# A change to a kernel

A Trainium2 kernel in raw Bass. Each change is traced through the code before it is run; then its result is given, and at the end why.

## The inputs

From the reference program:

~~~python
D_MODEL = 1024
BATCH = 1
SEQ = 256
DEPTH = 1
GRID_W = 64
CTX_LEN = 256
N_MIXERS = 2
A_HEADS = 4
A_DK = 128
A_DV = 256
N_DIR = 2
CHUNK = 64
D_FF = 2816
EPS = 1e-6
A_PROJ = 2 * A_HEADS * A_DK + A_HEADS * A_DV + D_MODEL + 2 * N_DIR * A_HEADS
N_A = sum(1 for i in range(DEPTH) if i % N_MIXERS == 0)
N_B = DEPTH - N_A
DEPTH_2 = 2
N_A_LAYERS = DEPTH_2 // 2
N_B_LAYERS = DEPTH_2 - N_A_LAYERS
N_SUBLAYERS = 3
GLA_HEADS = 4
GLA_DK = D_MODEL // 2 // GLA_HEADS
GLA_DV = D_MODEL // GLA_HEADS
GLA_GATE_RANK = 16
GLA_TAU = 16.0
GLA_CHUNK = 64
MLA_HEADS = 8
QK_NOPE = 128
QK_ROPE = 64
V_HEAD = 128
KV_LORA = 256
Q_LORA = 384
ROPE_THETA = 10000.0
Q_BLOCK = 128
MAX_POS_OFFSET = 1024
_drawn_inputs = setup_inputs
def setup_inputs(seed=0):
    out = dict(first_inputs(seed))
    for name, value in second_inputs(seed + 1).items():
        if name != "x":
            out[name + "_2"] = value
    return out
def setup_inputs(seed=0):
    import zlib
    import numpy as np
    out = dict(_drawn_inputs(seed))
    spreads = {}
    factors = {'g_ffn': 3.145,
     'a_head_gain': 5.197,
     'f_b_conv': 8.0,
     'kv_cond_b_2': 8.0,
     'mla_g_q_2': 3.983}
    for name, (base, spread) in spreads.items():
        noise = np.random.default_rng([zlib.crc32(name.encode()), seed]).standard_normal(out[name].shape)
        drawn = base * np.exp(spread * noise) if base else spread * noise
        out[name] = __import__('jax').numpy.asarray(drawn.astype(out[name].dtype))
    for name, factor in factors.items():
        out[name] = (out[name] * factor).astype(out[name].dtype)
    return out
~~~

## The kernel

This version passes the check below. Parts that the changes do not touch are left out, as marked.

~~~python
import concourse.bass as bass
from concourse import mybir
from contextlib import ExitStack
import numpy as np
D, SEQ, FF = 1024, 256, 2816
P = 128
DT = D // P
FT = FF // P
HEADS, DK, DV, CHUNK = 4, 128, 256, 64
MLA_HEADS, ROPE, Q_LORA = 8, 64, 384
EPS = 1e-6
TILES = 16
CW = TILES * P
FFN_CHUNKS = FT + FT // 2
C_LSTM = DT
C_FFN = [25, 58, 108, 141, 186]
# ... lines 17 to 19 left out
N_CHUNKS = C_FFN[-1] + FFN_CHUNKS
# ... lines 21 to 26 left out
FIRST_MODS = 16
# ... lines 28 to 30 left out
STAGES = ["lstm", "f0", "f1", "gla", "f2", "f3", "mla", "f4"]
NEXT = dict(zip(STAGES, ["f0", "f1", "gla", "f2", "f3", "mla", "f4", None]))
# ... lines 33 to 54 left out
def build(nc, w_stream, m_stream, w_gup, xT, ctxT, c_cols, c_row, c2_row, cols_d, const_d,
# ... lines 56 to 58 left out
    LN_EXP = "natural_log_exp_and_others"
    ctx = ExitStack()
    with ctx:
# ... lines 62 to 72 left out
        mring = sb("mring", [P, 2, D])
        X = sb("X", [P, 2, D])
# ... lines 75 to 77 left out
        cb = sb("cb", [P, D])
# ... lines 79 to 106 left out
        mrow = at("mrow", 4, [4, FIRST_MODS * P])
# ... lines 108 to 111 left out
        gfin = at("gfin", 0, [P, D])
        GU = at("GU", 0, [P, 2, 2, SEQ])
        XN = at("XN", 4, [P, D])
# ... lines 115 to 131 left out
        GV = at("GV", 24, [P, 2, D])
# ... lines 133 to 140 left out
        VM = at("VM", 8, [P, 2, D])
# ... lines 142 to 163 left out
        banks = ctx.enter_context(nc.psum_tensor("bank", [P, 8, 512], f32))
        bank = [banks[:, b] for b in range(8)]
# ... lines 166 to 175 left out
        s_hi, s_lo, s_pe = sem("chunk_rounded"), sem("chunk_rest"), sem("chunk_used")
# ... lines 177 to 182 left out
        units, units_ahead = [0], {}
# ... lines 184 to 193 left out
        def act_split(act, c):
# ... lines 195 to 197 left out
            if c >= HI_SLOTS:
                act.wait_ge(s_pe, c - HI_SLOTS + 1)
            nc.scalar.activation(w_hi(c, 0, CW), raw[:, c % RAW_SLOTS], ACT.Copy).then_inc(s_hi, 1)
        def dve_split(dve, c):
            if c >= N_CHUNKS:
                return
            units_ahead[c] = units[0]
            dve.wait_ge(s_hi, c + 1)
            nc.vector.tensor_tensor(w_lo(c, 0, CW), raw[:, c % RAW_SLOTS], w_hi(c, 0, CW).bitcast(f32),
                                    ALU.subtract).then_inc(s_lo, 1)
# ... lines 208 to 231 left out
        def pe_pair(pe, c, bk, hi=hhi, lo=hlo, last=True, wait=None, between=None):
# ... lines 233 to 240 left out
            if last:
                ins.then_inc(s_pe, 1)
        def pe_first_chunks(pe, u0, parts):
            for k in range(DT):
                pe.wait_ge(s_h, u0 + k + 1)
                for c, b, tiles in parts:
# ... lines 247 to 249 left out
                    if k == DT - 1:
                        ins.then_inc(s_pe, 1)
        def pe_wide(pe, c, k0, outs, his, los):
# ... lines 253 to 257 left out
            ins.then_inc(s_pe, 1)
# ... lines 259 to 262 left out
        def out_ready(stage, t, h):
            i = 2 * t + h
            return (s_pe, OUT_LAST[stage] + 1) if i == 3 else (s_yb, 3 * STAGES.index(stage) + i + 1)
        def tok(buf, k, t):
            return buf[:, k, t * P:(t + 1) * P]
        def pe_out_chunk(pe, c, k0, hi, lo, first, fourth=None):
            for g in range(2):
                for t, h in GROUPS:
                    if fourth is not None and (t, h, g) == (1, 1, 0):
                        pe.wait_ge(*fourth)
                    ins = mm3w(out_bank(t, h), c, g * D + h * 512, tok(hi, k0 + g, t), tok(lo, k0 + g, t),
                               first and g == 0)
            ins.then_inc(s_pe, 1)
        TAIL = [(i, n) for i in range(4) for n in range(2)]
        HEAD_TAIL = [(0, 0), (1, 0), (2, 0), (0, 1), (1, 1), (2, 1), (3, 0), (3, 1)]
        def pe_out_last(pe, c0, k0, hi, lo, order=TAIL, first=lambda: None, second=lambda: None, mid=None):
            for i, n in order:
# ... lines 280 to 284 left out
                for g in range(2):
# ... lines 286 to 288 left out
                    ins = mm3w(out_bank(t, h), c0 + n, g * D + h * 512, tok(hi, k, t), tok(lo, k, t), False)
                if i == 3:
                    ins.then_inc(s_pe, 1)
# ... lines 292 to 295 left out
        N_X1, N_CTX, N_GHEAD, N_KVL, N_QL = 0, 1, 2, 6, 7
        def sq(n):
            return SQF if n < N_KVL else SQL
        def act_squares(act, n, src, wait=None, table=True):
            if table:
                act.preload_act_table_set(LN_EXP)
# ... lines 302 to 315 left out
        def act_rstd(act, n, dim):
            act.wait_ge(s_stat, n + 1)
            if n:
                act.wait_ge(s_rstd, n)
            nc.scalar.activation(lnt[:], bank[7][:, (n % 2) * SEQ:(n % 2 + 1) * SEQ], ACT.Ln, bias=eps[:, 0:1],
                                 scale=1.0 / dim).then_inc(s_ln, 1)
            act.wait_ge(s_ln, n + 1)
            nc.scalar.activation(rstd[:, n % 2], lnt[:], ACT.Exp, scale=-0.5).then_inc(s_rstd, 1)
# ... lines 324 to 339 left out
        for _name in ("x1", "ctx", "f0", "f1", "gla", "f2", "f3", "kv", "mla", "f4"):
            MODULATED[_name] = _n
            _n += 8 if _name in ("x1", "ctx") else 4 if _name == "kv" else 10
        def dve_modulate(dve, n, A, sh, stage, src, hi=hhi, lo=hlo):
# ... lines 344 to 357 left out
        def act_modulate(act, sh, stage, hi=hhi):
# ... lines 359 to 363 left out
        for _name in ("x1", "ctx", "lstm_y", "f0", "f1", "gla", "gla_y", "f2", "f3", "kv", "mla", "mla_y", "f4"):
# ... lines 365 to 379 left out
        PRE = {"f0": (24, 32, 2), "f1": (M_COND[0], M_COND[0] + 8, 3), "gla": (M_COND[0] + 24, M_COND[0] + 32, 4),
# ... lines 381 to 383 left out
        POST_COEF = {"f1": 10, "gla": 11, "f2": 12, "f3": 13, "mla": 14, "f4": 15}
# ... lines 385 to 388 left out
        OUT_LAST = {"lstm": C_LSTM + 16, "gla": C_GLA + 16, "mla": C_MLA_OUT + 3}
        for _f in range(5):
            OUT_LAST[f"f{_f}"] = C_FFN[_f] + FFN_CHUNKS - 1
# ... lines 392 to 420 left out
        def dve_half(dve, n):
# ... lines 422 to 426 left out
            nc.vector.tensor_scalar(uu[:, n:n + 1], ss[:, n, 0:1], 1.0 / D, EPS, ALU.mult, ALU.add).then_inc(s_uu, 1)
        def act_row_rstd(act, n, src, wait, out=False, between=None):
# ... lines 429 to 443 left out
            alink(act, nc.scalar.activation(rl[:, n:n + 1], ss[:, n, 1:2], ACT.Ln, bias=uu[:, n:n + 1], scale=1.0 / D))
            nc.scalar.activation(rr[:, n:n + 1], rl[:, n:n + 1], ACT.Exp, scale=-0.5).then_inc(s_rr, 1)
        def act_boundary(act, stage):
            pre = NEXT[stage]
            act.preload_act_table_set(LN_EXP)
# ... lines 449 to 615 left out
        def mods(dve, n):
            for _ in range(n):
                dve_mod_unit(dve, units[0])
                units[0] += 1
        def dve_mod_bias(dve, a, b):
            dve.wait_ge(s_mused, b - FIRST_MODS)
            link(dve, nc.vector.tensor_tensor(mod[:, a:b], mod[:, a:b], cols[:, a:b], ALU.add))
# ... lines 623 to 626 left out
        def dve_gate_coef(dve, stage):
            if stage in PLAIN:
                a = 16 if stage == "lstm" else 40
                dve.wait_ge(s_mused, a + 8 - FIRST_MODS)
                nc.vector.tensor_tensor(mod[:, a:a + 8], mod[:, a:a + 8], cols[:, a:a + 8], ALU.add).then_inc(s_cgo, 1)
                return
            layer, sub, w = {"f1": (0, 0, 0.5), "gla": (0, 1, 1.0), "f2": (0, 2, 0.5),
                             "f3": (1, 0, 0.5), "mla": (1, 1, 1.0), "f4": (1, 2, 0.5)}[stage]
            a = M_COND[layer] + (3 * sub + 2) * DT
            nc.vector.scalar_tensor_tensor(out=coef[:, POST_COEF[stage]], in0=mod[:, a:a + DT], scalar=w,
                                           in1=ng(layer, sub, 1), op0=ALU.mult, op1=ALU.mult).then_inc(s_cgo, 1)
        def dve_pre_coef(dve, pre):
# ... lines 639 to 643 left out
            else:
                layer, sub = {"f1": (0, 0), "gla": (0, 1), "f2": (0, 2), "f3": (1, 0), "mla": (1, 1), "f4": (1, 2)}[pre]
# ... lines 646 to 661 left out
        def pe_ffn(pe, f):
            c0, name = C_FFN[f], f"f{f}"
            pe.wait_ge(s_lo, c0 + 2)
            for t in range(2):
                for k in range(DT):
                    pe.wait_ge(s_h, second_ready(name, k) if t else first_ready(name, k))
                    ins = mm3p(bank[4 + t][:], c0, k, tok(hhi, k, t), tok(hlo, k, t), k == 0)
                    if t and k == DT - 1:
                        ins.then_inc(s_pe, 2)
# ... lines 671 to 684 left out
            for t in range(2, FT):
# ... lines 686 to 701 left out
                ins.then_inc(s_pe, 1)
# ... lines 703 to 725 left out
            else:
                pe_out_last(pe, c0 + FT + last, 2 * last, hid_hi, hid_lo, mid=lambda: pe_turn_out(pe, 0))
                pe_turn_out(pe, 1)
        def conv_columns(t):
            return [cols[:, COL[n][0] + t:COL[n][0] + t + 1] for n in ("cw0", "cw1", "cw2", "cb")]
        def act_ffn(act, f, rows=lambda t: None, after=()):
            c0, after = C_FFN[f], dict(after)
            act_split(act, c0 + 2)
            act.wait_ge(s_fill, f + 1)
            nc.scalar.activation(TW[:, 0], bank[4][:], ACT.Copy).then_inc(s_ub, 1)
            if f == 3:
                for b in range(2):
                    act_scaled(act, "kv", 0, range(4 * b, 4 * b + 4))
            act_split(act, c0 + 3)
            act.wait_ge(s_pe, c0 + 2)
            nc.scalar.activation(TW[:, 1], bank[5][:], ACT.Copy).then_inc(s_ub, 1)
            if f == 3:
                for b in range(2):
                    act_scaled(act, "kv", 1, range(4 * b, 4 * b + 4))
            act_split(act, c0 + 4)
            act_split(act, c0 + 5)
            if f == 0:
                act.wait_ge(s_c2, 16)
                nc.scalar.activation(cb2, cb2, ACT.Silu).then_inc(s_cb, 1)
            for t in range(FT):
                if t < 2:
                    act.wait_ge(s_ft, f + 1)
                    gate = up_bank(t)[:, 0:SEQ]
                else:
                    b, gate = up_pair(t), GU[:, t % 2, 0]
                    act.wait_ge(s_pe, c0 + t + 1)
                    if t >= 4:
                        act.wait_ge(s_prod, FT * f + t - 1)
                    nc.scalar.activation(GU[:, t % 2], banks[:, b:b + 2, SEQ:], ACT.Copy).then_inc(s_part, 1)
                    act_split(act, c0 + t + 4)
                    act.wait_ge(s_add, ADDS * f + t - 1)
                if f == 0:
                    w = conv_columns(t)
                    nc.scalar.activation(CG, gate, ACT.Identity, bias=w[3], scale=w[1]).then_inc(s_cstep, 1)
                    act.wait_ge(s_conv, t + 1)
                    gate = CG
                nc.scalar.activation(SG[:, t % 3], gate, ACT.Silu).then_inc(s_silu, 1)
                act.wait_ge(s_prod, FT * f + t + 1)
                nc.scalar.activation(hid_hi[:, t], T[:, t % 3], ACT.Copy).then_inc(s_hidhi, 1)
                rows(t)
            for d in range(FT // 2 - 1):
                if d < FT // 2 - 2:
                    act_split(act, c0 + FT + d + 4)
                if d == 2:
                    act_gate_row(act, f"f{f}", (4, 5))
                if d == 3 and f == 0:
                    act.wait_ge(s_gft, 1)
                    for h in range(2):
                        nc.scalar.activation(gfin[:, h * 512:(h + 1) * 512], bank[6 + h][:], ACT.Copy)\
                            .then_inc(s_gfin, 1)
                if d in after:
# ... lines 782 to 788 stand in the diff
                dve.wait_ge(s_hidhi, FT * f + t + 1)
                nc.vector.tensor_tensor(hid_lo[:, t], T[:, t % 3], hid_hi[:, t].bitcast(f32),
                                        ALU.subtract).then_inc(s_hid, 1)
            for t in range(FT):
                for c in (2, 3, 4, 5) if t == 0 else () if t <= 2 else (t + 3,):
                    dve_split(dve, c0 + c)
                    if f == 3 and c < 4:
                        for b in range(2):
                            dve_kv_piece(dve, c - 2, b)
                if t < 2:
                    gate, value = up_bank(t)[:, 0:SEQ], up_bank(t)[:, SEQ:]
                else:
                    b, (gate, value) = up_pair(t), (GU[:, t % 2, m] for m in range(2))
                    dve.wait_ge(s_part, ADDS * f + t - 1)
                    nc.vector.tensor_tensor(GU[:, t % 2], GU[:, t % 2], banks[:, b:b + 2, 0:SEQ], ALU.add)\
                        .then_inc(s_add, 1)
                    mods(dve, min(UP_UNITS[f][t], 1))
                if f == 0:
                    w = conv_columns(t)
                    dve.wait_ge(s_cstep, 2 * t + 1)
                    if t >= 2:
                        dve.wait_ge(s_add, t - 1)
                    nc.vector.scalar_tensor_tensor(out=CG[:, 64:256], in0=gate[:, 0:192], scalar=w[0], in1=CG[:, 64:256],
                                                   op0=ALU.mult, op1=ALU.add).then_inc(s_cstep, 1)
                    dve.wait_ge(s_cstep, 2 * t + 2)
                    nc.vector.scalar_tensor_tensor(out=CG[:, 0:192], in0=gate[:, 64:256], scalar=w[2], in1=CG[:, 0:192],
                                                   op0=ALU.mult, op1=ALU.add).then_inc(s_conv, 1)
                if t:
                    rest(t - 1)
                dve.wait_ge(s_silu, FT * f + t + 1)
                if t == 0:
                    dve.wait_ge(s_h, U["kv"] + 4 if f == 3 else U[f"f{f}"] + 11)
                if FT * f + t > 2:
                    dve.wait_ge(s_hid, FT * f + t - 2)
                if t >= 2:
                    dve.wait_ge(s_add, ADDS * f + t - 1)
                nc.vector.tensor_tensor(T[:, t % 3], SG[:, t % 3], value, ALU.mult).then_inc(s_prod, 1)
                mods(dve, UP_UNITS[f][t] if t < 2 else max(UP_UNITS[f][t] - 1, 0))
                after_up(t)
            rest(FT - 1)
            for d in range(FT // 2):
                if d < FT // 2 - 1:
                    dve_split(dve, c0 + FT + d + 3)
                mods(dve, DOWN_UNITS[f][d])
                if d in after:
                    after[d]()
        s_in = [sem(f"inputs_loaded{j}") for j in range(8)]
        s_gup, s_c2 = sem("gla_gate_weights_loaded"), sem("second_c_loaded")
        s_out = sem("output_stored")
        s_bc = sem("decay_rows_broadcast")
        s_scol, s_c4h, s_c4 = sem("c_silu"), sem("c_rounded"), sem("c_split")
        s_mrow, s_mT, s_mm0 = sem("first_mods_rows"), sem("first_mods_columns"), sem("first_mods_read")
        s_xt, s_xc = sem("x_tokens_transposed"), sem("x_tokens_copied")
        s_cb = sem("c_rows_silu")
        s_eps = sem("eps_set")
        s_qk, s_vb = sem("qk_bank_read"), sem("v_bank_read")
# ... lines 845 to 859 left out
        def pe_lstm(pe):
            c = C_LSTM
            pe.wait_ge(s_c4, 1)
            for k in range(DT):
                if k == 4:
                    pe.wait_ge(s_in[6], 16)
                    pe_stat(pe, N_X1)
# ... lines 867 to 870 left out
                ins.then_inc(s_pe, 1)
            pe.wait_ge(s_mrow, 4)
            for m in range(FIRST_MODS):
                ins = nc.tensor.transpose(bank[4][:, 4 * m:4 * m + 4], mrow[:, m * P:(m + 1) * P], ident[0:4, 0:4])
# ... lines 875 to 897 left out
            ins.then_inc(s_pe, 1)
# ... lines 899 to 953 left out
            pe.wait_ge(s_in[5], 16)
            pe.wait_ge(s_gd, 1)
            pe.wait_ge(s_vb, 4)
            rows(0)
            for st in range(4):
                ins = nc.tensor.transpose(bank[1][:, st * 36:(st + 1) * 36], ut[:, st * P:(st + 1) * P],
                                          ident[0:36, 0:36])
            for t in range(2):
                ins = nc.tensor.transpose(bank[1][:, (4 + t) * 36:(5 + t) * 36], th[:, t * P:(t + 1) * P],
                                          ident[0:36, 0:36])
            ins.then_inc(s_uT, 1)
            values(3)
            pe.wait_ge(s_uc, 1)
            scores(0)
            output_gate(0)
            rows(1)
            output_gate(1)
            scores(1)
            pe.wait_ge(s_vb, 8)
            head_rows(0, 0)
            head_rows(0, 1)
            output_gate(2)
            rows(2)
            scores(2)
            head_rows(1, 0)
            head_rows(1, 1)
            rows(3)
            output_gate(3)
            scores(3)
            head_rows(2, 0)
            head_rows(2, 1)
            pe.wait_ge(s_os, 4)
            turn_head(0)
            head_rows(3, 0)
            turn_head(1)
            head_rows(3, 1)
            turn_head(2)
            out_chunk(0)
            turn_head(3)
            out_chunk(1)
            pe.wait_ge(s_y1, 2 * HEADS)
            pe_gate_row(pe, "lstm", (5, 6))
            pe_out_last(pe, c + 15, 4, hhi, hlo, HEAD_TAIL, lambda: out_chunk(2), lambda: out_chunk(3))
        def act_lstm(act):
            c = C_LSTM
            act.wait_ge(s_in[0], 16)
            nc.scalar.activation(scol[:], ccol[:], ACT.Silu).then_inc(s_scol, 1)
            act.wait_ge(s_scol, 1)
            act.wait_ge(s_eps, 1)
            for n in range(2):
                nc.scalar.activation(c4[:, :, 2 * n:2 * n + 1], scol[:, :, n:n + 1], ACT.Copy).then_inc(s_c4h, 1)
            for j in range(4):
                act_split(act, j)
            act_squares(act, N_X1, lambda j: XF[:, j], lambda j: (s_in[3], 16), False)
            act_split(act, 4)
# ... lines 1009 to 1021 stand in the diff
            act_split(act, c + 3)
            act_rstd(act, N_CTX, D)
            act_modulate(act, lambda j: modc[:, j:j + 1], "ctx", chi)
            act.wait_ge(s_xt, 1)
            for t in range(2):
                nc.scalar.activation(xrow(t, 1), out_bank(t, 1), ACT.Copy).then_inc(s_xc, 1)
            act.wait_ge(s_in[4], 16)
            nc.scalar.activation(cb[:], cb[:], ACT.Silu).then_inc(s_cb, 1)
            act.preload_act_table_set(LN_EXP)
            def values_read(half):
                act.wait_ge(s_pe, c + 7 + 2 * half)
                for b in (1, 3):
                    nc.scalar.activation(V[:, b, 2 * half:2 * half + 2, 0:DV],
                                         bank[b + 4 * half][:].rearrange("p (h v) -> p h v", h=2), ACT.Copy)\
                        .then_inc(s_vb, 1)
            for j in range(9):
                if j > 1:
                    act_split(act, c + j + 2)
                if j == 6:
                    values_read(0)
                if j == 4:
                    act.wait_ge(s_gr, 1)
                    alink(act, nc.scalar.activation(ga[:], gf[:], ACT.Abs))
                    alink(act, nc.scalar.activation(ga[:], ga[:], ACT.Exp, scale=-1.0))
                    nc.scalar.activation(ga[:], ga[:], ACT.Ln, bias=1.0).then_inc(s_ga, 1)
                if j == 6:
                    act.wait_ge(s_gr, 2)
                    nc.scalar.activation(gb[:], ga[:], ACT.Exp, scale=-1.0).then_inc(s_ga, 1)
            def decay(h, d):
                e = EF[h % 2]
                act.wait_ge(s_arg, 4 * h + 4)
                if h >= 2:
                    act.wait_ge(s_num, 2 * h - 2)
                for st in range(2):
                    nc.scalar.activation(e[:, d, st], bank[2][:, d * SEQ:(d + 1) * SEQ], ACT.Exp,
                                         bias=uc[:, st, 32 * d + h:32 * d + h + 1]).then_inc(s_e, 1)
                nc.scalar.activation(e[:, d, 2:4], e[:, d, 2:4], ACT.Exp).then_inc(s_e, 1)
            def gate_read(j):
                act.wait_ge(s_pe, c + 9 + j + 1)
                nc.scalar.activation(flat(OS[:, 2 * j:2 * j + 2]), bank[3][:], ACT.Copy).then_inc(s_os, 1)
            def first_direction(h, t):
                u = 2 * h + t
                act.wait_ge(s_rc, u + 1)
                if h:
                    act.wait_ge(s_yn, u - 1)
                nc.scalar.activation(YA[:, t], row_bank(t, 0)[:, 0:DV], ACT.Identity,
                                     scale=den[:, u, 0:1]).then_inc(s_y0, 1)
            def rows_rstd(h, t):
                u = 2 * h + t
                act.wait_ge(s_y1, u + 1)
                alink(act, nc.scalar.activation(junk[:, t * DV:(t + 1) * DV], YA[:, t], ACT.Square,
                                                accum_out=yr[:, u, 0:1]))
                alink(act, nc.scalar.activation(yr[:, u, 1:2], yr[:, u, 0:1], ACT.Ln, bias=eps[:, 0:1],
                                                scale=1.0 / DV))
                nc.scalar.activation(yr[:, u, 2:3], yr[:, u, 1:2], ACT.Exp, scale=-0.5).then_inc(s_yr, 1)
# ... lines 1077 to 1080 left out
            act.wait_ge(s_uc, 1)
            decay(0, 1)
            decay(0, 0)
            values_read(1)
            act_split(act, c + 11)
            gate_read(0)
            decay(1, 1)
            decay(1, 0)
            act_split(act, c + 12)
            gate_read(1)
            first_direction(0, 0)
            first_direction(0, 1)
            rows_rstd(0, 0)
            rows_rstd(0, 1)
            act_split(act, c + 13)
            gate_read(2)
            decay(2, 1)
            decay(2, 0)
            act_split(act, c + 14)
            first_direction(1, 0)
            first_direction(1, 1)
            rows_rstd(1, 0)
            rows_rstd(1, 1)
            act_split(act, c + 15)
            decay(3, 1)
            decay(3, 0)
            gate_read(3)
            act.wait_ge(s_os, 4)
            nc.scalar.activation(OS[:], OS[:], ACT.Sigmoid).then_inc(s_sg, 1)
            act.preload_act_table_set(LN_EXP)
            first_direction(2, 0)
            first_direction(2, 1)
            round_head(0)
            rows_rstd(2, 0)
            rows_rstd(2, 1)
            first_direction(3, 0)
            act_split(act, c + 16)
            round_head(1)
            first_direction(3, 1)
            round_head(2)
            rows_rstd(3, 0)
            rows_rstd(3, 1)
            act_split(act, c + 17)
            act.wait_ge(s_arg, 4 * HEADS)
            act_gate_row(act, "lstm", (5, 6))
            round_head(HEADS - 1)
            act_split(act, c + 18)
        def dve_lstm(dve):
            c = C_LSTM
            nc.vector.memset(eps[:], EPS)
            nc.vector.memset(c4[:].bitcast(f32), 0.0).then_inc(s_eps, 1)
            nc.vector.memset(gi[:], 0.0)
            nc.vector.memset(ut[:], 0.0)
            nc.vector.memset(mt[:], 0.0)
            nc.vector.memset(th[:], 0.0)
# ... lines 1136 to 1143 stand in the diff
                                    bank[4][:, 0:4 * FIRST_MODS].rearrange("p (m t) -> p m t", t=2), AX.X, ALU.add)\
                .then_inc(s_mm0, 1)
            dve.wait_ge(s_mm0, 1)
            pm = CG[:, 0:2 * FIRST_MODS].rearrange("p (m t) -> p t m", t=2)
            nc.vector.tensor_tensor(modc[:], pm[:, 1], cols[:, 0:FIRST_MODS], ALU.add)
            link(dve, nc.vector.tensor_tensor(mod[:, 0:FIRST_MODS], pm[:, 0], cols[:, 0:FIRST_MODS], ALU.add))
            dve_coef_pre(dve, 1, 8, col("g_mix", 0, 8))
            dve_modulate(dve, N_X1, cq(1), mcol(0), "x1", XF)
            dve_coef_pre(dve, 0, 8, col("g_mix", 0, 8), modc)
            dve_split(dve, c + 2)
            dve_split(dve, c + 3)
            for j in range(2):
                dve.wait_ge(s_pe, c + j + 1)
                nc.vector.tensor_copy(flat(Q[:, 2 * j:2 * j + 2]), bank[4 + j][:]).then_inc(s_qk, 1)
            dve_modulate(dve, N_CTX, cq(0), lambda j: modc[:, j:j + 1], "ctx", XC, chi, clo)
            nc.vector.memset(gf[:], 0.0)
            dve.wait_ge(s_xt, 1)
            for t in range(2):
                nc.vector.tensor_copy(xrow(t, 0), out_bank(t, 0)).then_inc(s_xc, 1)
            two = lambda x: x.rearrange("p (a b) -> p a b", a=2)
            dve_split(dve, c + 4)
            dve.wait_ge(s_pe, c + 3)
            link(dve, nc.vector.tensor_scalar(g_all[:], bank[7][:], col("b_gate"), None, ALU.add))
            nc.vector.tensor_copy(gi[0:4], g_all[0:4])
            nc.vector.tensor_copy(two(gi[32:36]), two(g_all[32:36])[:, :, ::-1])
            nc.vector.tensor_copy(gf[0:4], g_all[64:68])
            nc.vector.tensor_copy(two(gf[32:36]), two(g_all[96:100])[:, :, ::-1]).then_inc(s_gr, 1)
            mods(dve, 2)
            for j in range(2):
                dve_split(dve, c + 3 + j + 2)
                dve.wait_ge(s_pe, c + 3 + j + 1)
                for n in range(2):
                    a = 2 + 2 * j + n
                    nc.vector.tensor_scalar(K[:, 2 * j:2 * j + 2, (1 - n) * SEQ:(2 - n) * SEQ],
                                            bank[4 + a % 3][:].rearrange("p (m t) -> p m t", m=2),
                                            DK ** -0.5, None, ALU.mult).then_inc(s_qk, 1)
                mods(dve, 2)
            dve.wait_ge(s_ga, 1)
            link(dve, nc.vector.scalar_tensor_tensor(out=gf[:], in0=gf[:], scalar=0.0, in1=ga[:], op0=ALU.min,
                                                     op1=ALU.subtract))
            link(dve, nc.vector.tensor_tensor_scan(g_all[0:36], ones[0:36, 0:1].to_broadcast([36, 512]), gf[:], 0.0,
                                                   ALU.mult, ALU.add))
            link(dve, nc.vector.tensor_tensor(gi[:], gi[:], g_all[0:36], ALU.subtract))
            link(dve, nc.vector.tensor_tensor_scan(gf[:], gi[:], gi[:], 0.0, ALU.max, ALU.max))
            nc.vector.tensor_tensor(ga[:], gf[:], g_all[0:36], ALU.add).then_inc(s_gr, 1)
            nc.vector.tensor_copy(ut[0:4], gi[0:4])
            nc.vector.tensor_copy(two(ut[32:36]), two(gi[32:36])[:, :, ::-1])
            nc.vector.tensor_scalar(mt[0:4], gf[0:4, SEQ:], -1.0, None, ALU.mult)
            nc.vector.tensor_scalar(mt[32:36], gf[32:36, SEQ:][:, ::-1], -1.0, None, ALU.mult)
            mods(dve, 2)
            dve_split(dve, c + 7)
            mods(dve, 2)
            dve_split(dve, c + 8)
            dve.wait_ge(s_ga, 2)
            nc.vector.tensor_copy(th[0:4], gb[0:4, SEQ:])
            nc.vector.tensor_copy(th[32:36], gb[32:36, SEQ:][:, ::-1]).then_inc(s_gd, 1)
            mods(dve, 2)
            def values_read(half):
                if half == 0:
                    nc.vector.memset(V[:, :, :, DV:], 1.0)
                dve.wait_ge(s_pe, c + 7 + 2 * half)
# ... lines 1205 to 1208 left out
            mods(dve, 2)
            dve_split(dve, c + 9)
            dve.wait_ge(s_uT, 1)
            nc.vector.tensor_copy(flat(uc[:]), bank[1][:, 0:216]).then_inc(s_uc, 1)
            mods(dve, 2)
            dve_split(dve, c + 10)
# ... lines 1215 to 1267 left out
                    nc.vector.tensor_tensor(hlo[:, j], T[:, j % 4], hhi[:, j].bitcast(f32), ALU.subtract)\
                        .then_inc(s_h, 1)
            dve.wait_ge(s_in[5], 16)
            exponents(0)
            mods(dve, 2)
            dve_gate_coef(dve, "lstm")
            values_read(1)
            dve_split(dve, c + 11)
            weighted(0)
            mods(dve, 1)
            exponents(1)
            mods(dve, 1)
            weighted(1)
            invert(0, 0)
            directions(0, 0)
            invert(0, 1)
            directions(0, 1)
            dve_split(dve, c + 12)
            normalise(0, 0)
            normalise(0, 1)
            mods(dve, 1)
            exponents(2)
            mods(dve, 1)
            weighted(2)
            invert(1, 0)
            directions(1, 0)
            invert(1, 1)
            directions(1, 1)
            exponents(3)
            normalise(1, 0)
            normalise(1, 1)
            dve_split(dve, c + 13)
            mods(dve, 1)
            weighted(3)
            invert(2, 0)
            mods(dve, 1)
            directions(2, 0)
            invert(2, 1)
            directions(2, 1)
            gated(0)
            invert(3, 0)
            rest_head(0)
            gated(1)
            normalise(2, 0)
            normalise(2, 1)
            directions(3, 0)
            invert(3, 1)
            gated(2)
            directions(3, 1)
            rest_head(1)
            dve_split(dve, c + 14)
            normalise(3, 0)
            normalise(3, 1)
            rest_head(2)
            dve_split(dve, c + 15)
            gated(HEADS - 1)
# ... lines 1324 to 1330 stand in the diff
            dve_split(dve, c + 18)
        def pe_swiglu(pe, f):
            pe_ffn(pe, f)
        def act_swiglu(act, f):
            stage = f"f{f}"
            def rows(t):
                if f == 3 and t == 1:
                    act.dma_start(CG.bitcast(i32), pos_d.partition_broadcast(P)).then_inc(s_pos, 16)
# ... lines 1339 to 1352 stand in the diff
                    return
                bias(dve, f)
# ... lines 1355 to 1362 stand in the diff
            dve_ffn(dve, f, gates, after)
            dve_boundary(dve, stage)
        s_vf = sem("gla_first_values")
        s_gb, s_z, s_zr = sem("gla_bank_read"), sem("gate_products"), sem("gate_products_read")
        s_gln, s_gsc, s_gex = sem("gla_gate_ln"), sem("gla_gate_scan"), sem("gla_gate_exp")
        s_qkd, s_gvb, s_r = sem("gla_qk_decayed"), sem("gla_v_bank_read"), sem("gla_r_bank_read")
        s_att, s_attr, s_kut = sem("gla_scores"), sem("gla_scores_read"), sem("gla_keys_transposed_read")
        s_upd, s_st, s_o = sem("gla_updates"), sem("gla_states"), sem("gla_head_output")
        def upd(n):
            return bank[2 + n % 2][:, (n // 2) * DV:(n // 2 + 1) * DV]
        def gla_bank(h):
            return bank[(5, 6)[h % 2]]
        def pe_gla(pe):
            c = C_GLA
            pe.wait_ge(s_lo, c + 2)
            for t in range(2):
                for k in range(DT):
                    pe.wait_ge(s_h, second_ready("gla", k) if t else first_ready("gla", k))
                    ins = mm3w(bank[4 + t][:], c + k // 4, (k % 4) * 512, tok(hhi, k, t), tok(hlo, k, t), k == 0)
                    if t and k % 4 == 3:
                        ins.then_inc(s_pe, 1)
                    if t == 0 and k == DT - 2:
                        pe_pre(pe, "gla", 1)
                if t == 0:
                    ins.then_inc(s_vf, 1)
            pe.wait_ge(s_lo, c + 3)
            for k in range(DT):
                ins = mm3(bank[6][:, 0:SEQ], c + 2, k, hhi[:, k], hlo[:, k], k == 0)
            ins.then_inc(s_pe, 1)
            pe_pair(pe, c + 3, 7)
            pe.wait_ge(s_gb, 1)
            pe.wait_ge(s_gvb, 2)
            pe.wait_ge(s_gup, 16)
            for h in range(HEADS):
                ins = mm(bank[4 + h // 2][:, (h % 2) * SEQ:(h % 2 + 1) * SEQ], wgu[:, h * DK:(h + 1) * DK], glow[:],
                         h % 2 == 0)
            ins.then_inc(s_z, 1)
            pe_pair(pe, c + 4, 6)
            pe.wait_ge(s_gb, 2)
            pe_pair(pe, c + 5, 7)
            pe.wait_ge(s_zr, 2)
            pe_pair(pe, c + 6, 4)
            his = [lambda k, t=t: tok(hhi, k, t) for t in range(2)]
            los = [lambda k, t=t: tok(hlo, k, t) for t in range(2)]
            for j in range(2):
                pe_wide(pe, c + 7 + j, 4 * j, [bank[2][:], bank[3][:]], his, los)
            def gate(j):
                if j >= 2:
                    pe.wait_ge(s_r, j - 1)
                pe_pair(pe, c + 9 + j, (6, 4)[j % 2])
            def scores(h):
                if h:
                    pe.wait_ge(s_attr, h)
                    pe.wait_ge(s_kut, h)
                for t in range(2):
# ... lines 1418 to 1477 left out
            pe_gate_row(pe, "gla", (4, 5))
# ... lines 1479 to 1481 left out
        def act_gla(act):
            c = C_GLA
            act.wait_ge(s_pe, c)
# ... lines 1485 to 1489 left out
            act.wait_ge(s_pe, c + 2)
# ... lines 1491 to 1515 left out
            def gate_read(j):
                act.wait_ge(s_pe, c + 9 + j + 1)
# ... lines 1518 to 1535 left out
            for h in range(HEADS):
# ... lines 1537 to 1539 left out
                act_rstd(act, N_GHEAD + h, DV)
# ... lines 1541 to 1545 left out
            act_gate_row(act, "gla", (4, 5))
            act_split(act, c + 18)
            act_boundary(act, "gla")
        def dve_gla(dve):
            c = C_GLA
            dve_gate_coef(dve, "gla")
            for j in range(2, 4):
                dve_split(dve, c + j)
            def read(j):
                dve_split(dve, c + 4 + j)
                dve.wait_ge(s_pe, c + 3 + j)
# ... lines 1557 to 1563 left out
                if j:
                    mods(dve, 1)
# ... lines 1566 to 1585 left out
            dve_split(dve, c + 9)
            mods(dve, 1)
            dve.wait_ge(s_pe, c + 9)
            for t in range(2):
                nc.vector.tensor_copy(GV[:, t, 512:], bank[2 + t][:]).then_inc(s_gvb, 1)
            mods(dve, 1)
            dve_split(dve, c + 10)
# ... lines 1593 to 1627 left out
            dve_split(dve, c + 11)
            mods(dve, 1)
            states(0)
            dve_split(dve, c + 12)
            mods(dve, 1)
            masked(1)
            dve_split(dve, c + 13)
            mods(dve, 1)
            states(1)
            dve_split(dve, c + 14)
# ... lines 1638 to 1643 left out
            dve_split(dve, c + 15)
            mods(dve, 2)
            finish_head(2)
            finish_head(3)
            dve_split(dve, c + 16)
            mods(dve, 1)
            for j in range(17, 19):
                dve_split(dve, c + j)
            bias(dve, "gla")
            dve_pre_coef(dve, "f2")
            dve_boundary(dve, "gla")
# ... lines 1655 to 1717 left out
        def pe_kv(pe):
# ... lines 1719 to 1730 left out
            ins.then_inc(s_pe, 1)
# ... lines 1732 to 1735 left out
            for n, (t, half, b) in enumerate(VALUE_BANKS):
# ... lines 1737 to 1742 left out
                for k in range(2):
                    ins = mm3w(bank[b][:], VALUES, k * D + half * 512, tok(lhi, k, t), tok(llo, k, t), k == 0)
            ins.then_inc(s_pe, 1)
        def act_kv(act):
            act_split(act, DQ)
            act_squares(act, N_KVL, lambda j: halves(4)[j], lambda j: (s_pe, LATENT + 1), False)
            act_split(act, KEYS)
            act_rstd(act, N_KVL, 256)
# ... lines 1751 to 1753 left out
            act.wait_ge(s_pe, KEYS + 1)
# ... lines 1755 to 1757 left out
            act_rstd(act, N_QL, Q_LORA)
            act_latent(act, 2, 3, qhi)
            act_split(act, UQ1)
            act.wait_ge(s_pe, VALUES + 1)
            for t, half, b in VALUE_BANKS[1::2]:
                nc.scalar.activation(VM[:, t, half * 512:(half + 1) * 512], bank[b][:], ACT.Copy).then_inc(s_vm, 1)
        def dve_kv(dve):
            dve_split(dve, DQ)
            dve_latent(dve, 0, 2, N_KVL, "g_kv", halves(4))
            dve_split(dve, KEYS)
            dve_gate_coef(dve, "mla")
            dve_split(dve, VALUES)
            dve_split(dve, DQ_UQ)
            dve.wait_ge(s_cs, 1)
            dve.wait_ge(s_pe, ROPE_K + 1)
            dve_rope(dve, KR[:, 0], KR[:, 1], *halves(5), s_kr)
            dve.wait_ge(s_pe, KEYS + 1)
# ... lines 1775 to 1782 left out
            dve_split(dve, UQ1)
            dve.wait_ge(s_pe, VALUES + 1)
# ... lines 1785 to 1788 left out
        def pe_mla(pe):
# ... lines 1790 to 1793 left out
            for j, s0, count in ((DQ_UQ, 8, 2), (UQ1, 0, 5), (UQ2, 0, 5)):
# ... lines 1795 to 1801 left out
                ins.then_inc(s_pe, 1)
# ... lines 1803 to 1851 left out
        def act_mla(act):
            c = C_MLA_OUT
            act_split(act, UQ2)
            for b in range(4):
                if b < 2:
                    act_split(act, c + b)
                act.wait_ge(s_pe, (UQ2 if b else UQ1) + 1)
# ... lines 1859 to 1884 left out
        def dve_mla(dve):
            c = C_MLA_OUT
            dve_split(dve, UQ2)
            dve.wait_ge(s_pe, UQ1 + 1)
            dve_rope(dve, QR[:, 0], QR[:, 1], *[bank[b][:].rearrange("p (g t) -> p g t", g=2) for b in (6, 7)], s_qr)
            for j in range(2):
                dve_split(dve, c + j)
# ... lines 1892 to 1922 left out
            mods(dve, 2)
            for j in range(2, 6):
                dve_split(dve, c + j)
                mods(dve, 1)
            bias(dve, 4)
            dve_pre_coef(dve, "f4")
            dve_boundary(dve, "mla")
        def pe_rest(pe):
            pe_swiglu(pe, 1)
            pe_gla(pe)
            pe_swiglu(pe, 2)
            pe_swiglu(pe, 3)
            pe_kv(pe)
            pe_mla(pe)
            pe_swiglu(pe, 4)
        def act_rest(act):
            act_swiglu(act, 1)
            act_gla(act)
            act_swiglu(act, 2)
            act_swiglu(act, 3)
            act_kv(act)
            act_mla(act)
            act_swiglu(act, 4)
        def dve_rest(dve):
            dve_swiglu(dve, 1)
            dve_gla(dve)
            dve_swiglu(dve, 2)
            dve_swiglu(dve, 3)
            dve_kv(dve)
            dve_mla(dve)
            dve_swiglu(dve, 4)
        @block.tensor
        def _(pe):
            pe_lstm(pe)
            pe_pre(pe, "f0", 0)
            pe_swiglu(pe, 0)
            pe_rest(pe)
        @block.scalar
        def _(act):
            act_lstm(act)
            act_boundary(act, "lstm")
            act_swiglu(act, 0)
            act_rest(act)
        @block.vector
        def _(dve):
            dve_lstm(dve)
            dve_boundary(dve, "lstm")
            dve_swiglu(dve, 0)
            dve_rest(dve)
        @block.sync
        def _(sp):
            sp.dma_start(ccol[:], c_cols).then_inc(s_in[0], 16)
            unit = [0]
            def rows(n):
                for u in range(unit[0], min(n, N_UNITS)):
                    if unit_ahead(u) is not None:
                        sp.wait_ge(s_mused, unit_ahead(u) + 1)
                    sp.dma_start(unit_row(u), m_stream[u]).then_inc(s_mod[unit_slot(u)], 16)
                    unit[0] = u + 1
            def chunks(a, b):
                for c in range(a, b):
# ... lines 1984 to 1990 stand in the diff
            sp.dma_start(con[:, 0:2 * P], const_d[:, 0:2 * P]).then_inc(s_in[6], 16)
            chunks(4, 6)
            sp.dma_start(cols[:], cols_d).then_inc(s_in[1], 16)
            chunks(6, 10)
            sp.dma_start(XC[:], ctxT).then_inc(s_in[2], 16)
            chunks(10, 12)
            sp.dma_start(con[:, 2 * P:], const_d[:, 2 * P:]).then_inc(s_in[5], 16)
            chunks(12, N_CHUNKS)
            rows(N_UNITS)
            for t in range(2):
                for b in range(2):
                    sp.wait_ge(s_fo, 2 * t + 2)
                    sp.dma_start(out_d[:, 4 * b:4 * b + 4, t * P:(t + 1) * P],
                                 OUT[:, 4 * b:4 * b + 4, t * P:(t + 1) * P]).then_inc(s_out, 16)
            sp.wait_ge(s_out, 64)
        @block.gpsimd
        def _(pool):
            pool.wait_ge(s_lo, C_LSTM + 1)
            pool.dma_start(cb[:], c_row.partition_broadcast(P)).then_inc(s_in[4], 16)
            pool.wait_ge(s_bc, HEADS)
            pool.dma_start(cb2, c2_row.partition_broadcast(P)).then_inc(s_c2, 16)
def _feature_cols(a):
    import numpy as np
    return np.asarray(a).reshape(-1, P).T
def _tiles(w):
    k, m = w.shape
    return w.reshape(k // P, P, m // P, P).transpose(1, 2, 0, 3)
def _by_output(w):
    return _tiles(w).reshape(P, -1, CW).transpose(1, 0, 2)
def _by_input(w):
    return _tiles(w).transpose(0, 2, 1, 3).reshape(P, -1, CW).transpose(1, 0, 2)
def _wide(w):
    k, m = w.shape
    return w.reshape(k // P, P, m // 512, 512).transpose(1, 2, 0, 3).reshape(P, -1, CW).transpose(1, 0, 2)
def _up_pairs(w):
    k = w.shape[0]
    t = _tiles(w).reshape(P, 2, FT, k // P, P)
    return t.transpose(0, 2, 1, 3, 4).reshape(P, FT, CW).transpose(1, 0, 2)
def _padded(a, width):
    import numpy as np
    out = np.zeros(a.shape[:-1] + (width,), a.dtype)
    out[..., :a.shape[-1]] = a
    return out
def _constants():
    import numpy as np
    con = np.zeros((P, N_CONST), np.float32)
    def put(name, a):
        at, w = CON[name]
        con[:a.shape[0], at:at + w] = a.reshape(a.shape[0], -1)
    put("ident", np.eye(P, dtype=np.float32))
    put("ones", np.ones((P, P), np.float32))
    sel = np.zeros((36, 8, P), np.float32)
    for d in range(2):
        for h in range(4):
            sel[32 * d + h, d * 4 + h] = 1
# ... lines 2046 to 2059 left out
def kernel(**inputs):
# ... lines 2061 to 2066 left out
    wg = np.zeros((D, P), np.float32)
# ... lines 2068 to 2082 left out
    stream = [w_mod[:, :FIRST_MODS * P].reshape(DT, P, CW), _by_output(w_in[:, :512]),
# ... lines 2084 to 2091 left out
              kv_b[:, :, 1].reshape(2, P, D).transpose(1, 0, 2).reshape(1, P, CW),
# ... lines 2093 to 2108 left out
    data = {
        "w_stream": w_stream, "m_stream": rows.reshape(-1, P, D), "w_gup": v["gla_w_gate_up_2"][0],
        "xT": features(v["x"]), "ctxT": features(v["ctx"]),
        "c_cols": np.stack([_feature_cols(v["c"]), _feature_cols(v["c_ctx"])], axis=2),
        "c_row": v["c"].reshape(D), "c2_row": v["c_2"].reshape(D), "cols_d": cols, "const_d": _constants(),
# ... lines 2114 to 2125 left out
    return np.ascontiguousarray(np.asarray(y).transpose(2, 1, 0)).reshape(1, SEQ, D)
~~~

## The check

Each version is built for the chip and then run in the instruction-level simulator with its race detector on. The run must end, and the outputs must be finite and agree with the reference within bounds. A version can fail by a data race, a semaphore race, a deadlock, NaN or inf, wrong values, a read of memory that it has not written, or a refusal by the build. The simulator fills memory that was never written with NaN and refuses most reads of bytes that still belong to an earlier tile.

## Change 1, to the kernel above

~~~diff
--- before.py
+++ after.py
@@ -782,7 +782,7 @@
                     after[d]()
         UP_UNITS = [[2, 1, 1, 0, 1] + [1, 0, 1, 1, 0] * 3 + [1, 0], [2, 1] + [1] * 20, [2, 1] + [1] * 20,
                     [2, 1] + [1] * 20, [0] + [1] * 8 + [0] * 13]
-        DOWN_UNITS = [[2, 1, 2, 1, 2, 1, 2, 2, 2, 0, 0]] + [[2, 1, 2, 1, 2, 1, 2, 1, 1, 0, 0]] * 3 + [[0] * 11]
+        DOWN_UNITS = [[1] * 9 + [0, 0]] + [[2] * 7 + [1, 1, 0, 0]] * 3 + [[0] * 11]
         def dve_ffn(dve, f, after_up=lambda t: None, after=()):
             c0, after = C_FFN[f], dict(after)
             def rest(t):
@@ -1009,13 +1009,13 @@
             act_split(act, 5)
             act_split(act, 6)
             act_split(act, 7)
-            act.preload_act_table_set(LN_EXP)
-            act_rstd(act, N_X1, D)
             act_split(act, c)
             act_split(act, c + 1)
             act.wait_ge(s_pe, 8)
-            for g in range(4):
+            for g in range(2):
                 nc.scalar.activation(mrow[:, g * 512:(g + 1) * 512], bank[g][0:4], ACT.Copy).then_inc(s_mrow, 1)
+            act.preload_act_table_set(LN_EXP)
+            act_rstd(act, N_X1, D)
             act_modulate(act, mcol(0), "x1")
             act_split(act, c + 2)
             act_squares(act, N_CTX, lambda j: XC[:, j], lambda j: (s_in[2], 16), False)
@@ -1136,8 +1136,12 @@
             dve.wait_ge(s_c4h, 2)
             nc.vector.tensor_tensor(c4[:, :, 1:4:2], scol[:], c4[:, :, 0:4:2].bitcast(f32), ALU.subtract)\
                 .then_inc(s_c4, 1)
-            for j in range(c + 2):
+            for j in range(c + 1):
                 dve_split(dve, j)
+            dve.wait_ge(s_pe, 8)
+            for g in range(2, 4):
+                nc.vector.tensor_copy(mrow[:, g * 512:(g + 1) * 512], bank[g][0:4]).then_inc(s_mrow, 1)
+            dve_split(dve, c + 1)
             dve.wait_ge(s_in[1], 16)
             dve.wait_ge(s_mT, 1)
             nc.vector.tensor_reduce(CG[:, 0:2 * FIRST_MODS],
@@ -1324,7 +1328,6 @@
             mods(dve, 1)
             rest_head(HEADS - 1)
             dve_split(dve, c + 16)
-            mods(dve, 3)
             dve_mod_bias(dve, 24, 40)
             dve_pre_coef(dve, "f0")
             dve_split(dve, c + 17)
@@ -1339,14 +1342,14 @@
             act_ffn(act, f, rows, {7: lambda: act_cos_sin(act)} if f == 3 else ())
             act_boundary(act, stage)
         def bias(dve, stage):
-            a, b = {0: (48, 72), 1: (72, 96), "gla": (96, 120), 2: (120, 152), 3: (160, 184), 4: (184, 200)}[stage]
+            a, b = {0: (48, 64), 1: (72, 96), "gla": (96, 112), 2: (120, 152), 3: (160, 184), 4: (184, 200)}[stage]
             dve_mod_bias(dve, a, b)
         def dve_swiglu(dve, f):
             stage = f"f{f}"
             def gates(t):
-                if (f, t) in ((0, 4), (3, 4), (4, 9)):
+                if (f, t) in ((0, 4), (1, 9), (2, 9), (3, 4), (4, 9)):
                     if f:
-                        dve_mod_bias(dve, *((152, 160) if f == 3 else (200, 208)))
+                        dve_mod_bias(dve, *{1: (64, 72), 2: (112, 120), 3: (152, 160), 4: (200, 208)}[f])
                     dve_gate_coef(dve, stage)
             def coefs():
                 if f == 4:
@@ -1355,8 +1358,6 @@
                 dve_pre_coef(dve, NEXT[stage])
                 if f == 2:
                     dve_pre_coef(dve, "kv")
-            if f in (1, 2):
-                dve_gate_coef(dve, stage)
             after = {FT // 2 - 2: coefs}
             if f == 3:
                 after.update({0: lambda: dve_angles(dve, 0), 1: lambda: dve_angles(dve, 1)})
@@ -1984,7 +1985,8 @@
                     if c >= RAW_SLOTS:
                         sp.wait_ge(s_pe, c - RAW_SLOTS + 1)
                     sp.dma_start(raw[:, c % RAW_SLOTS], w_stream[STREAM[c]]).then_inc(s_raw[c % RAW_SLOTS], 16)
-                    ahead = units_ahead[c - 2] if c > DT + 3 else -2
+                    within = any(f + 7 <= c < f + FFN_CHUNKS + 2 for f in C_FFN)
+                    ahead = units_ahead[c - (1 if within else 2)] if c > DT + 3 else -2
                     rows(ahead + (3 if ahead >= COND_UNITS else 2))
             chunks(0, 4)
             sp.dma_start(XF[:], xT).then_inc(s_in[3], 16)
~~~

### Trace

1. The hunks in order.
 - `DOWN_UNITS`: modulation units issued per down step of each FFN.
 - `act_lstm`: ACT copies banks 0 and 1 to `mrow`; table preload and `act_rstd(N_X1)` move behind them.
 - `dve_lstm`: splits 0..8, wait `s_pe` 8, DVE copies banks 2 and 3 to `mrow`, then split 9.
 - `dve_lstm` end: `mods(dve, 3)` removed before `dve_mod_bias(dve, 24, 40)`.
 - `bias`: ranges for f0 and gla shortened. `gates`: new points (1,9) and (2,9) with biases (64,72) and (112,120).
 - Early `dve_gate_coef` for f1 and f2 removed.
 - SP: `ahead` uses `units_ahead[c - 1]` inside the FFN windows.

2. The `mrow` copies. ACT writes columns 0..1023 from banks 0 and 1; DVE writes 1024..2047 from banks 2 and 3. Both wait `s_pe` 8, so chunks 0..7 are done. Increments are 2 + 2 = 4, and the PE's `pe.wait_ge(s_mrow, 4)` is met only by all four. Is there a bank conflict? The two engines read different banks. A VectorE copy with one PSUM input and an SBUF output is legal by the Trainium skill's PSUM page.

3. Can DVE's wait for `s_pe` 8 close a cycle? PE needs splits 0..7; DVE issues splits 0..8 first. Split 8 waits `s_hi` 9, and ACT issues `act_split(act, c)` (c = 8) before its own wait. PE's statistics need squares that ACT issued before split 4. Then ACT preloads the table and runs Ln and Exp after `s_stat`; Copy needs no particular set, since the Trainium skill's ScalarE page says copy is in every set. `act_rstd` still precedes `act_modulate`. No cycle here.

4. SP. For c = f+7, `c - 1` = f+6, which DVE splits at t = 3, after units of t ≤ 2 that need no later chunk. At the top, c = f+FFN_CHUNKS+1 reads f+33, split at d = 8 (8 + 25 = 33), again after units only. A row that waits for a slot waits for units traced before split c−1, whose chunk is already issued. The block for SP is traced after DVE, so the table is filled. The slot maps are left out; nothing printed makes this wait circular.

5. Unit totals. Old f0 down: 2+1+2+1+2+1+2+2+2 = 15; new 9. Old f1..f3: 13 each; new 16 each. Removed in lstm: 3. Old 15 + 39 + 3 = 57; new 9 + 48 = 57. The total is kept, so only intermediate deadlines can break. A deadline is `dve.wait_ge(s_mused, b - FIRST_MODS)`, issued on the same queue that issues units through `mods`.

6. Units in `dve_lstm`, from printed lines: 2 after `s_gr`; 2 × 2 in the K loop (6); 2 after `mt` (8); 2 after split c+7 (10); 2 after `th` (12); 2 after the values (14); 2 after `uc` (16); 2 after `exponents(0)` (18); then single ones after `weighted(0)`, `exponents(1)`, `normalise(0, 1)`, `exponents(2)`, split c+13, `invert(2, 0)` (24); one before `rest_head(HEADS - 1)` (25). Before the change there were 3 more, 28. `dve_mod_bias(24, 40)` needs 24, so 25 passes. The lstm gate needs 24 − 16 = 8 with 18 done, which passes too.

7. f0, t = 4. `gates` fires from `after_up(t)`, after both `mods` calls of the step. `UP_UNITS[0]` gives 2+1+1+0+1 = 5 for t = 0..4. `dve_gate_coef(dve, "f0")` is the plain branch with `a = 40`: it waits `s_mused` for 40 + 8 − 16 = 32. Does the new count reach 32? Old: 28 + 5 = 33, enough. New: 25 + 5 = 30, two short. The next units are at t = 5 on the same DVE queue, behind this wait.

8. Could unprinted lines supply two units? Lines 1215 to 1267 and the boundary are left out. A bound comes from the whole run: the f4 list is 8 units and columns run to 208, so 192 units exist and 184 precede f4's; `bias(dve, 4)` indeed needs 200 − 16 = 184. Old printed units without gla: 28 + 15 + 15 + 3 × (23 + 13) + 6 = 172. Twelve remain for gla and anything unprinted. Gla prints 1+1+1+1+1+2+1 = 8 plus one for each `read(j)` with j nonzero, and its own gaps also include split points (c+10, c+14) where neighbours carry a unit. So 12 fit in gla with none over for lstm. The left-out lines between split c+10 and `exponents(0)` are mainly helper definitions; the unit pair for split c+10 is the printed one after `exponents(0)`. The old first trips agree: 28 + 2 + 1 + 1 = 32 at t = 2, then a zero, then the first unit of the second kind. Two unseen units in lstm cannot be excluded, but nothing printed shows them.

9. The remaining deadlines through f3, on the printed count with gla at 12. f0 end: 25 + 15 + 9 = 49 against 64 − 16 = 48. f1 t = 9: 49 + 11 = 60 against 56. f1 end: 88 against 80. gla end: 100 against 96. f2 t = 9: 111 against 104. f2 end: 139 against 136. f3 t = 4: 145 against 144. f3 end: 178 against 168. All hold.

10. The moved biases. f1's gate uses 48 + 16 = 64..72, biased at t = 9 just before; f2's uses 112..120 likewise. The following pre coefficients need 48..64 and 96..112, which the shortened ranges cover. ACT's `act_gate_row` runs at d = 2, after t = 9, and the order of `s_cgo` increments stays. These moves close.

11. Weighing. The copies, the new SP lookahead and the shifted biases all hold. The one deadline that the printed counts do not meet is the f0 gate at t = 4, with 30 units issued and 32 awaited by the engine that must issue them. On that count DVE never passes the wait, on any schedule, and PE, ACT and SP stop behind it. The forecast is a hang in f0, with the doubt that left-out lines in lstm could hold two more units.

Verdict before the run: it deadlocks (chance of passing: 35 in 100).

### Result

The version deadlocked.

~~~text
DeadlockException: Deadlock detected!
simulate(): machine quiescent with 12 timeline(s) still parked — deadlock:
  Core 0: DVE waits for an instruction of its own.
  Core 0: DVE is stuck at I-11124 (TensorTensor, kernel.py:631): mod_used (Sem111) is 30 and must be >= 32. DVE I-11130 (TensorScalarPtr, kernel.py:613) would add 1, but comes 3 instructions after this wait, on the same engine; 161 more instructions would add to it.
  Core 0: PL is stuck at I-14549 (EventSemaphore, just after kernel.py:2013): barrier_Pool_Activation_PE_DVE_SP_gather (Sem96) is 0 and must be >= 4. ACT I-14540 (Drain, just after kernel.py:468) would add 1, but comes 1208 instructions after I-8541, where ACT is stuck; 3 more instructions would add to it.
  Core 0: ACT is stuck at I-8541 (Activation, kernel.py:764): hidden_parts_added (Sem14
~~~

## Trying a fix

Step 7 found this: DVE is parked at line 631 with mod_used at 30 against 32, and its next unit, I-11130, comes behind the wait. The f0 gate point must follow two more units; t = 9, used by three other stages, supplies them without restoring lstm work.

~~~diff
--- before.py
+++ after.py
@@ -1348,5 +1348,5 @@
             stage = f"f{f}"
             def gates(t):
-                if (f, t) in ((0, 4), (1, 9), (2, 9), (3, 4), (4, 9)):
+                if (f, t) in ((0, 9), (1, 9), (2, 9), (3, 4), (4, 9)):
                     if f:
                         dve_mod_bias(dve, *{1: (64, 72), 2: (112, 120), 3: (152, 160), 4: (200, 208)}[f])
~~~

Steps 5 to 9 of f0 add 1, 0, 1, 1 and 0 units, so 33 are issued before the wait for 32. ACT reads the gate row only at d = 2, and the order of the s_cgo increments stays. The patch moves no unit, so later deadlines keep their margins. The risks are a left-out PE use of the f0 gate before t = 9 and row slots beyond f0, where the changed lookahead is still unproved. Chance of passing: 82 in 100.

The patched version passed the check.

The run confirms that the gate point at t = 9 closes the wait and that the later deadlines hold in the simulator; the patched version was not run on a chip. It cures the fault and keeps every hunk of the change; the f0 gate point that it moves stood at t = 4 before the change as well. It gives up the earlier f0 coefficient. By the printed counts t = 7, where the count is exactly 32, would also meet the wait; it was not run. No run tested the SP hunk alone.

## Why change 1 failed

The rule comes from the code and the message: a wait cannot be met by increments issued later on the same engine. A chip would hang too, because the Trainium skill's PSUM page calls the VectorE queue strict FIFO (chip not run). Before the change the three units of `mods(dve, 3)` protected the f0 gate, with one unit to spare.

The trace in hindsight. The forecast was right. Step 7 decided it, with step 6 supplying the lstm count. Step 8 rested on left-out lines ("mainly helper definitions", "12 fit in gla"); its doubt about two unseen units in the lstm part is settled by the message. The patched version's pass shows that the deadlines of step 9, the `mrow` copies and the SP lookahead hold together in the simulator; no second fault was named.

To carry over. When a change moves or removes units of work that raise a semaphore, recount the running total at every wait on it, not only the overall sum, and check whether the missing increments sit later on the waiting engine's own queue.
